# A change to a kernel

A Trainium2 kernel in raw Bass. Each change is traced through the code before it is run; then its result is given, and at the end why.

## The inputs

From the reference program:

~~~python
D_MODEL = 1024
BATCH = 1
SEQ = 512
DEPTH = 1
D_MIX = D_MODEL
D_ATTN = D_MIX // 2
D_LRU = D_MIX - D_ATTN
HEAD_DIM = 64
N_ATTN_HEADS = D_ATTN // HEAD_DIM
N_LRU_BLOCKS = 8
LRU_BLOCK = D_LRU // N_LRU_BLOCKS
CONV_WIDTH = 4
LRU_C = 8.0
Q_BLOCK = 128
N_GROUPS = 4
EXPERTS_PER_GROUP = 4
N_EXPERTS = N_GROUPS * EXPERTS_PER_GROUP
TOP_K_IN_GROUP = 2
D_EXPERT = D_MODEL // 2
LN_EPS = 1e-5
RMS_EPS = 1e-6
NEG_INF = -1e30
DEEPNORM_ALPHA = (2.0 * DEPTH) ** 0.25
DEEPNORM_BETA = (8.0 * DEPTH) ** -0.25
D_IN = 3 * D_ATTN + N_ATTN_HEADS + 2 * D_LRU
_first_inputs = first_inputs
_narrow_inputs = first_inputs
GRID_W = 64
CTX_LEN = 256
NA_HEADS = 8
NA_WIN_R = 8
NA_WIN_C = 16
GQA_HEADS = 8
GQA_KV_HEADS = 2
ROPE_THETA = 10000.0
N_EXPERTS_2 = 32
TOP_K = 4
D_FF = D_MODEL
SWIGLU_LIMIT = 7.0
SWIGLU_ALPHA = 1.702
EXPERT_BLOCK = 128
NORM_EPS = 1e-6
NA_WIDTH = NA_HEADS * HEAD_DIM
GQA_WIDTH = GQA_HEADS * HEAD_DIM
GQA_KV_WIDTH = GQA_KV_HEADS * HEAD_DIM
def setup_inputs(seed=0):
    out = dict(first_inputs(seed))
    for name, value in second_inputs(seed + 1).items():
        if name != "x":
            out[name + "_2"] = value
    return out
def setup_inputs(seed=0):
    import zlib
    import numpy as np
    out = dict(_drawn_inputs(seed))
    spreads = {}
    factors = {'ctx_2': 6.953,
     'c_ctx_2': 2.818,
     'b_mod_2': 8.0,
     'g_pre_mix_2': 8.0,
     'g_post_mix_2': 8.0,
     'g_pre_ffn_2': 8.0,
     'g_post_ffn_2': 28.038,
     'rpb_2': 51.382,
     'g_qnorm_2': 8.0,
     'g_knorm_2': 8.0,
     'b_router_2': 47.466,
     'b_gu_2': 43.319,
     'b_dn_2': 64.0}
    for name, (base, spread) in spreads.items():
        noise = np.random.default_rng([zlib.crc32(name.encode()), seed]).standard_normal(out[name].shape)
        drawn = base * np.exp(spread * noise) if base else spread * noise
        out[name] = __import__('jax').numpy.asarray(drawn.astype(out[name].dtype))
    for name, factor in factors.items():
        out[name] = (out[name] * factor).astype(out[name].dtype)
    return out
~~~

## The kernel

This version passes the check below. Parts that the changes do not touch are left out, as marked.

~~~python
from collections import namedtuple
from contextlib import ExitStack, contextmanager
import concourse.bass as bass
from concourse import mybir
F32 = mybir.dt.float32
F32R = mybir.dt.float32r
I32 = mybir.dt.int32
U32 = mybir.dt.uint32
ALU = mybir.AluOpType
ACT = mybir.ActivationFunctionType
AX = mybir.AxisListType
P = 128
D = 1024
KD = D // P
T = 512
TT = T // P
CTX = 256
TC = CTX // P
HD = 64
NH = 8
DA = 512
# ... lines 22 to 24 left out
HI_SLOTS = 3
# ... lines 26 to 45 left out
    before = nc.snapshot_sems()
# ... lines 47 to 62 left out
    s.after, s.offset, s.ahead, s.ahead_landed = after, offset, 0, ()
    s.raw = pieces([k.ring[:, i, :] for i in range(slots)], split)
    s.lo = pieces([k.ring_lo[:, i, :] for i in range(slots)], split)
    s.hi = pieces([k.hi_ring[:, i, :] for i in range(HI_SLOTS)] + list(more_hi), split)
# ... lines 67 to 74 left out
    dst = s.raw[c % slots]
    if len(src.shape) == 3:
        dst = dst.rearrange("p (a b) -> p a b", a=src.shape[1])
# ... lines 78 to 113 left out
def chunk_halves(pe, k, s, c, width, per=0, j=0):
    pe.wait_ge(s.lo_made, per * j + c + 1)
    hi = s.hi[c % len(s.hi)].rearrange("p (a b) -> p a b", b=width)
    lo = s.lo[c % len(s.lo)].rearrange("p (a b) -> p a b", b=width)
    return hi, lo
NBIAS = 6 * KD
COLUMNS = {}
def column_rows(a):
    rows = [("conv_w", a["conv_w"].rearrange("o w (j p) -> (o w j) p", p=P)),
            ("conv_b", a["conv_b"].rearrange("o (j p) -> (o j) p", p=P)),
            ("b_rg", a["b_rg"].rearrange("o (j p) -> (o j) p", p=P)),
            ("b_ig", a["b_ig"].rearrange("o (j p) -> (o j) p", p=P)),
            ("lam", a["lru_lambda"].rearrange("o (j p) -> (o j) p", p=P)),
            ("g_lru", a["g_lru"].rearrange("o (j p) -> (o j) p", p=P)),
# ... lines 128 to 133 left out
    at = 0
# ... lines 135 to 139 left out
    at = COLUMNS[name][0] + j
# ... lines 141 to 144 left out
class Modulation:
# ... lines 146 to 158 left out
    def load(self, pool, c):
        slot, n = self.place[c], self.use(c)
        if n:
            pool.wait_ge(self.s.acc, [b for b in range(c) if self.place[b] == slot][-1] + 1)
        _, w, _, piece = self.jobs[c // KD][0:4]
# ... lines 164 to 179 left out
    def sum(self, k, pe, jobs):
        for i in jobs:
            pe.wait_ge(self.s.acc, KD * (i + 1))
            if i >= 2:
                pe.wait_ge(self.s.reduced, i - 1)
            for kd in range(KD):
                bank = k.psum[:, self.pairs[i % 2] + kd // 4, P * (kd % 4):P * (kd % 4) + P]
                ins = pe.transpose(bank, self.acc[i % NACC][:, kd * P:(kd + 1) * P], k.ident[:])
            ins.then_inc(self.s.summed, 1)
    def put(self, k, dve, jobs):
        for i in jobs:
# ... lines 191 to 193 left out
            pair = k.psum[:, self.pairs[i % 2]:self.pairs[i % 2] + 2, :].rearrange("p b (m n) -> p (b m) n", n=P)
# ... lines 195 to 210 left out
    def copy_rows(self, k, act):
        n = len(self.jobs)
        act.wait_ge(self.s.rows_turned, 1)
        act.activation(k.arena[0:n * KD, ROWS_AT:ROWS_AT + P], k.psum[0:n * KD, 6, 0:P], ACT.Copy).then_inc(self.s.rows_made, 1)
    def store_rows(self, k, sp):
        for i, job in enumerate(self.jobs):
            k.mod_stores += 1
            sp.dma_start(job[7].rearrange("o (k p) -> (o k) p", p=P),
                         k.arena[i * KD:(i + 1) * KD, ROWS_AT:ROWS_AT + P]).then_inc(k.mod_stored, 16)
ZEROS_AT = 24596
DECAY_AT = 3
def first_in(nc, k, a, xn, u, chunks, whole, ada, acc, later, held):
    rows, nrows = column_rows(a)
    outs = [(n, use, i) for n, ch in enumerate(chunks) for use in ch["uses"]
            for i in range(TT if use["kind"] == "T" else 2)]
    after = [sum(o[0] <= n for o in outs) for n in range(len(chunks))]
    at = k.small
# ... lines 228 to 234 left out
    turned, bias_turned = k.psum[:, 0, 0:nrows], k.psum[:, 1, 0:2 * NBIAS]
    direct = [k.psum[:, i, 0:KD] for i in range(2)]
    zeros = k.arena[0:1, ZEROS_AT:ZEROS_AT + RPB_PAD]
    PAIRS, TURN = (2, 4), (6, 7, 2, 3, 4, 5, 6, 7)
    with stage(nc) as ctx:
        s = sems(nc, ctx, "in1", "loaded", "made", "cols_turned", "copied", "sig", "done", "silu", "zero", "padded", "ready",
# ... lines 241 to 280 left out
        def _(pool):
            link = chain(pool, s.done)
            link(pool.memset(k.ident[:], 0.0))
            pool.affine_select(out=k.ident[:], in_=k.ident[:], compare_op=ALU.not_equal, fill=1.0, base=0,
                               pattern=[[-1, P]], channel_multiplier=1).then_inc(s.made, 1)
# ... lines 286 to 305 left out
            for c in range(len(mod.place)):
                if c == mod.early:
                    pool.wait_ge(s.turned, KD)
                mod.load(pool, c)
        @block.tensor
        def _(pe):
# ... lines 312 to 325 left out
            def turn_x(i):
                for t in range(TT):
                    ins = pe.transpose(k.psum[:, TURN[i], t * P:(t + 1) * P], xn[:, t, i * P:(i + 1) * P], k.ident[:])
                ins.then_inc(s.turned, 1)
            pe.wait_ge(s.loaded, 16 * (len(rows) + 2))
            pe.wait_ge(s.made, 1)
# ... lines 332 to 345 left out
            for kk in range(KD):
                if kk < 2:
                    pe.wait_ge(s.whole, kk + 1)
# ... lines 349 to 380 left out
        def _(act):
# ... lines 382 to 386 left out
            act.activation(k.silu[:], k.cols[:, COLUMNS["c1"][0]:COLUMNS["c1"][0] + 3 * KD], ACT.Sigmoid).then_inc(s.sig, 1)
# ... lines 388 to 393 left out
            for i in range(KD):
                act.wait_ge(s.turned, i + 1)
                if i >= 2:
                    act.wait_ge(s.u_lo, i - 1)
                act.activation(whole[i % 2], k.psum[:, TURN[i], :], ACT.Identity, bias=k.mod["sh1"][:, i:i + 1],
                               scale=k.mod["sc1"][:, i:i + 1]).then_inc(s.whole, 1)
                act.wait_ge(s.whole, i + 1)
                act.activation(u[0][:, i, :], whole[i % 2], ACT.Copy).then_inc(s.u_hi, 1)
# ... lines 402 to 415 left out
        def _(dve):
# ... lines 417 to 437 left out
            def put(i, name, extra):
                pair = k.psum[:, PAIRS[i]:PAIRS[i] + 2, :].rearrange("p b (m n) -> p (b m) n", n=P)
                dve.wait_ge(s.summed, i + 1)
                dve.tensor_reduce(total[i], pair, AX.X, ALU.add).then_inc(s.reduced, 1)
# ... lines 442 to 457 left out
            dve.tensor_copy(k.cols[:], turned).then_inc(s.copied, 1)
# ... lines 459 to 466 left out
            for t in range(TT):
                dve.tensor_scalar(xn[:, t, :], k.x[:, t, :], aggr[:, t, 0:1], rstd[:, t:t + 1],
                                  ALU.subtract, ALU.mult).then_inc(s.normed, 1)
# ... lines 470 to 479 left out
            for i in range(KD):
                dve.wait_ge(s.u_hi, i + 1)
                dve.tensor_tensor(u[1][:, i, :], whole[i % 2], u[0][:, i, :].bitcast(F32), ALU.subtract).then_inc(s.u_lo, 1)
# ... lines 483 to 494 left out
def normalise(nc, k, name, src, ntt, width, dst, centre, eps, gain=None, bias=None, store=None, gate=None):
    halves = width // 512
    with stage(nc) as ctx:
        s = sems(nc, ctx, name, "rows", "chain", "ready", "root", "done", "stored")
        at = k.small
# ... lines 500 to 584 left out
def gates_and_lru(nc, k, a, u, z, rest, small, cumulate, xb, gb, xc, r, ig, gl, out, fixed, mod_rows, mod):
# ... lines 586 to 588 left out
    with stage(nc) as ctx:
# ... lines 590 to 600 left out
        e, y, y2, log, turned = (small[:, 32 * i:32 * i + 32] for i in range(5))
# ... lines 602 to 606 left out
        def slot(n):
# ... lines 608 to 611 left out
        def _(pool):
# ... lines 613 to 627 left out
            pool.memset(fixed.parts[64:P].bitcast(F32), 0.0).then_inc(s.fixed, 1)
# ... lines 629 to 633 left out
        def _(sp):
# ... lines 635 to 642 left out
            def load_mod(n):
# ... lines 644 to 646 left out
                sp.dma_start(k.ring[:, slot(n), :], a["w_mod_2"][0, kd * P:(kd + 1) * P, c * CHUNK:(c + 1) * CHUNK]
                             ).then_inc(mod_landed[slot(n)], 16)
# ... lines 649 to 657 left out
        def _(dve):
            link = chain(dve, s.chain)
            def convolve(pair):
                for tap in (2, 1, 0):
                    for j in (2 * pair, 2 * pair + 1):
                        if tap == 2:
                            dve.wait_ge(s.taps, j + 1)
                        else:
                            dve.wait_ge(s.conv, 6 * pair + 2 * (2 - tap) + j % 2 - 1)
# ... lines 667 to 679 left out
            dve.wait_ge(s.turned, 1)
            link(dve.tensor_reduce(by_tile(turned), k.psum[:, 7, :].rearrange("p (t g m) -> p t m g", t=TT, g=GROUPS)[:, :, 0:NH, :],
                                   AX.X, ALU.add))
            dve.scalar_tensor_tensor(out=e, in0=turned, scalar=-1.0, in1=turned, op0=ALU.mult, op1=ALU.max).then_inc(s.absolute, 1)
# ... lines 684 to 688 left out
            for group in range(3):
                dve.tensor_tensor(padded[:, :, 32 * group:32 * group + NH], by_tile(turned), by_tile(log),
                                  ALU.subtract).then_inc(s.logged, 1)
# ... lines 692 to 705 left out
            dve.tensor_tensor(rest, summed, fixed.parts[0:NF].bitcast(F32), ALU.subtract).then_inc(s.part_rest, 1)
# ... lines 707 to 713 left out
        def _(pe):
            def modulate(n):
                c, kd = mod_chunks[n]
                if n >= 2:
                    pe.wait_ge(mod_landed[slot(n)], 16 * ((n - 2) // MOD_SLOTS + 1))
# ... lines 719 to 749 left out
            ins.then_inc(s.turned, 1)
# ... lines 751 to 761 left out
        def _(act):
# ... lines 763 to 795 left out
            act.activation(fixed.parts[0:NF], summed, ACT.Copy).then_inc(s.part_hi, 1)
# ... lines 797 to 800 left out
            act.activation(fixed.parts[32:32 + NH], rest[32:32 + NH], ACT.Copy).then_inc(s.part_hi, 1)
# ... lines 802 to 804 left out
            for b in range(CHUNK // 512):
                act.activation(mod_rows[32 * b:32 * b + 2, 0:512], k.psum[32 * b:32 * b + 2, 4, :], ACT.Copy)
            act.wait_ge(s.mod_used, len(mod_chunks))
            for b in (0, 1):
                act.activation(mod_rows[32 * b:32 * b + 2, 512:1024], k.psum[32 * b:32 * b + 2, 5, :], ACT.Copy)
def attend(nc, k, name, spec, probs, turned, make, first=(), ahead=()):
# ... lines 811 to 820 stand in the diff
        return (u - 4) // 2, (u - 4) % 2
    def leaving(u):
        return (u - 8) // TILES if u >= 8 and u % TILES == 0 and u < NU + 5 else None
    at, m = {}, len(first)
    for u in range(STEPS):
        if 2 <= u <= NU + 1:
            for i in range(len(parts(u - 2))):
                at["p", u - 2, i] = m
                m += 1
        for i in range(len(spec.late.get(u, ()))):
            at["l", u, i] = m
            m += 1
    needed = {}
    for u, groups in spec.late.items():
        for i, group in enumerate(groups):
            needed[group["by"]] = max(needed.get(group["by"], 0), at["l", u, i] + 1)
    logits = k.psum[:, 0:4, :].rearrange("p (b a) n -> p b (a n)", b=2)
    with stage(nc) as ctx:
        s = sems(nc, ctx, name, "scored", "biased", "max_ready", "exp_done", "inverted", "scaled", "turned", "rounded",
                 "split", "mixed", "out_hi", "out_lo")
        hooks = make(nc, ctx)
        neg_max, total, inverse = k.small[:, 0:2], k.small[:, 8:12], k.small[:, 16:20]
        block = ctx.enter_context(nc.Block())
        load_ahead(nc, k, block, name, ahead)
# ... lines 845 to 848 left out
        def bank(m, n):
            return k.psum[:, 4 + m % 2, 0:n]
        @block.gpsimd
        def _(pool):
            hooks.pool(pool)
        @block.tensor
        def _(pe):
            def fill(m, srcs):
                if m >= 2:
                    pe.wait_ge(s.split, m - 1)
                for i, src in enumerate(srcs):
                    ins = pe.transpose(k.psum[:, 4 + m % 2, i * P:(i + 1) * P], src, k.ident[:])
                ins.then_inc(s.turned, 1)
            def score(u):
                h, t = u // TILES, u % TILES
                if t == 0:
                    hooks.queries_ready(pe, h)
                if u in needed:
                    pe.wait_ge(s.split, needed[u])
                if u == 0 and first:
                    pe.wait_ge(s.split, len(first))
                if u >= 2:
                    pe.wait_ge(s.exp_done, u - 1)
                for cols, lhs, rhs, start, stop in spec.products(h, t):
                    ins = pe.matmul(logits[:, u % 2, cols], lhs, rhs, start=start, stop=stop)
                ins.then_inc(s.scored, 1)
            def turn_probs(u):
                pe.wait_ge(s.scaled, u + 1)
                for i, (g0, g1) in enumerate(parts(u)):
                    fill(at["p", u, i], [probs[u % 3][:, g * P:(g + 1) * P] for g in range(g0, g1)])
            def mix(pair, half):
                h = pair // 2
                last = 2 * pair + 1
                if half == 0:
                    pe.wait_ge(s.split, at["p", last, len(parts(last)) - 1] + 1)
                    if pair == 0:
                        hooks.values_ready(pe)
                    if pair % 2 == 0 and h >= 2:
                        pe.wait_ge(s.out_hi, h - 1)
                        if spec.splits:
                            pe.wait_ge(s.out_lo, h - 1)
                entries = spec.mix(h, pair % 2)
                middle = (len(entries) + 1) // 2
# ... lines 892 to 897 stand in the diff
                    ins = pe.matmul(dst, v_lo, p_hi, start=False, stop=n == len(entries) - 1)
                ins.then_inc(s.mixed, 1)
            for m, group in enumerate(first):
                fill(m, group["src"])
            for u in range(STEPS):
                if u < NU:
                    score(u)
                if 2 <= u <= NU + 1:
# ... lines 906 to 908 left out
                for i, group in enumerate(spec.late.get(u, ())):
                    fill(at["l", u, i], group["src"])
        @block.scalar
        def _(act):
            def rounded(m, dst, src):
                act.wait_ge(s.turned, m + 1)
                act.activation(dst, src, ACT.Copy).then_inc(s.rounded, 1)
            def exp(u):
                act.wait_ge(s.max_ready, u + 1)
                if u >= 3:
                    act.wait_ge(s.turned, at["p", u - 3, len(parts(u - 3)) - 1] + 1)
                if u >= 4:
                    act.wait_ge(s.inverted, u - 3)
                n = spec.n(u % TILES)
# ... lines 923 to 925 left out
            for m, group in enumerate(first):
                rounded(m, group["hi"], bank(m, group["hi"].shape[-1]))
            for u in range(STEPS):
                if 2 <= u <= NU + 1:
                    v = u - 2
                    if v >= 4 and v % 2 == 0:
# ... lines 932 to 938 stand in the diff
                for i, group in enumerate(spec.late.get(u, ())):
                    if group["after"]:
                        act.wait_ge(s.scored, group["after"])
                    rounded(at["l", u, i], group["hi"], bank(at["l", u, i], group["hi"].shape[-1]))
                hooks.act_step(act, u, s)
                if leaving(u) is not None:
                    h = leaving(u)
                    act.wait_ge(s.mixed, 4 * h + 4)
                    dst, rows = spec.out(h)[0], spec.out(h)[2]
                    act.activation(dst, k.psum[rows, 6 + h % 2, :], ACT.Copy).then_inc(s.out_hi, 1)
        @block.vector
        def _(dve):
            def rest(m, dst, src, half):
                dve.wait_ge(s.rounded, m + 1)
                dve.tensor_tensor(dst, src, half.bitcast(F32), ALU.subtract).then_inc(s.split, 1)
            def find_max(u):
                h, t = u // TILES, u % TILES
                dve.wait_ge(s.scored, u + 1)
                if spec.bias is not None:
                    part, bias = spec.bias(logits[:, u % 2, :], h, t)
# ... lines 959 to 962 left out
                dve.tensor_reduce(neg_max[:, u % 2:u % 2 + 1], logits[:, u % 2, 0:spec.n(t)], AX.X, ALU.max,
# ... lines 964 to 969 left out
            def scale(u):
                part = probs[u % 3][:, 0:spec.n(u % TILES)]
# ... lines 972 to 974 left out
            for m, group in enumerate(first):
                rows = group["rows"]
                rest(m, group["lo"], k.psum[rows, 4 + m % 2, 0:group["lo"].shape[-1]], group["hi"][rows])
            for u in range(STEPS):
                if u < NU:
                    find_max(u)
                if 1 <= u <= NU:
                    invert(u - 1)
                    scale(u - 1)
                if 2 <= u <= NU + 1:
# ... lines 985 to 990 stand in the diff
                    m, rows = at["l", u, i], group["rows"]
                    rest(m, group["lo"], k.psum[rows, 4 + m % 2, 0:group["lo"].shape[-1]], group["hi"][rows])
                hooks.dve_step(dve, u, s)
                if spec.splits and leaving(u - 1) is not None:
                    h = leaving(u - 1)
                    out_hi, out_lo, rows = spec.out(h)
                    dve.wait_ge(s.out_hi, h + 1)
                    dve.tensor_tensor(out_lo, k.psum[rows, 6 + h % 2, :], out_hi.bitcast(F32), ALU.subtract).then_inc(s.out_lo, 1)
def forgetting_attention(nc, k, a, q, kf, v, o, fixed, mod_rows, bias_rows, following, raw):
    keys = k.ring_lo[:, 0:2, :].rearrange("p a n -> p (a n)").rearrange("p (s j n) -> p s j n", s=2, j=4)
    k_hi, k_lo = keys[:, 0], keys[:, 1]
    values = k.ring_lo[:, 2:4, :].rearrange("p a n -> p (a n)").rearrange("p (s b n) -> p s b n", s=2, b=TT)
    v_hi, v_lo = values[:, 0], values[:, 1]
    padded = fixed.padded
    probs, turned = probabilities(k)
# ... lines 1006 to 1011 stand in the diff
        q_hi, q_lo = padded[:, h % 2, 0, t * P:n], padded[:, h % 2, 1, t * P:n]
        key_hi, key_lo = k_hi[:, h // 2, 0:n], k_lo[:, h // 2, 0:n]
        return [(cols, fixed.neg[:, h, :], fixed.parts[:, 0:n], True, False), (cols, q_hi, key_hi, False, False),
                (cols, q_lo, key_hi, False, False), (cols, q_hi, key_lo, False, False),
                (last, fixed.ident, fixed.causal, False, True)]
    def mix(h, pair):
        cols = slice(P * (h // 2), P * (h // 2) + P)
        return [(v_hi[:, b, cols], v_lo[:, b, cols], b, int(b > 2 * pair), 2) for b in range(2 * pair + 2)]
    def out(h):
        rows = slice(HD * (h % 2), HD * (h % 2) + HD)
        return o[rows, h // 2, :], None, rows
    spec.products, spec.mix, spec.out = products, mix, out
    def make(nc, ctx):
        s = sems(nc, ctx, "fap", "k_hi", "k_lo", "v_hi", "v_lo", "q_hi", "q_lo", "rows_loaded", "gain_loaded", "row",
                 "rows_made", "rows_stored", "w_landed")
        hooks = Parts()
        def halves(h, which):
            rows = slice(HD * (h % 2), HD * (h % 2) + HD)
            return padded[rows, h % 2, which, :], q[rows, h // 2, :]
# ... lines 1031 to 1074 left out
        def q_lo(dve, h):
            dve.wait_ge(s.q_hi, h + 1)
            dst, src = halves(h, 1)
            dve.tensor_tensor(dst, src, halves(h, 0)[0].bitcast(F32), ALU.subtract).then_inc(s.q_lo, 1)
        def key_hi(act, j):
            act.activation(k_hi[:, j, :], kf[:, j, :], ACT.Copy).then_inc(s.k_hi, 1)
        def key_lo(dve, j):
            dve.wait_ge(s.k_hi, j + 1)
            dve.tensor_tensor(k_lo[:, j, :], kf[:, j, :], k_hi[:, j, :].bitcast(F32), ALU.subtract).then_inc(s.k_lo, 1)
        def value_hi(act, i):
            act.activation(v_hi[:, 2 * i:2 * i + 2, :], v[:, 2 * i:2 * i + 2, :], ACT.Copy).then_inc(s.v_hi, 1)
        def value_lo(dve, i):
            dve.wait_ge(s.v_hi, i + 1)
            dve.tensor_tensor(v_lo[:, 2 * i:2 * i + 2, :], v[:, 2 * i:2 * i + 2, :],
                              v_hi[:, 2 * i:2 * i + 2, :].bitcast(F32), ALU.subtract).then_inc(s.v_lo, 1)
# ... lines 1090 to 1118 left out
        hooks.values_ready = lambda pe: pe.wait_ge(s.v_lo, 2)
        return hooks
    attend(nc, k, "fa", spec, probs, turned, make)
def block_one_mixer(nc, k, a):
# ... lines 1123 to 1131 left out
    arena = k.arena
# ... lines 1133 to 1136 left out
    def area(first, n, cols, dtype=F32):
# ... lines 1138 to 1144 left out
    def put_f(dst, j0, offset=0, scale=1.0):
# ... lines 1146 to 1167 left out
    fixed.parts, fixed.third = tail[:, 1024:1024 + T], k.hi_ring[:, 0, 1024:1024 + T]
# ... lines 1169 to 1177 left out
    halves = [k.hi_ring[:, i, :].rearrange("p (j n) -> p j n", n=T) for i in range(3)] + [area(12288, 4, T, F32R)]
# ... lines 1179 to 1181 left out
    branches.whole = [x[:, j, :] for x in (o, lru) for j in range(4)]
    branches.gain = [col(k, name, j) for name in ("g_attn", "g_lru") for j in range(4)]
    branches.parts = (lru, o)
# ... lines 1185 to 1189 left out
    rows = [k.rows[:, 0, :]] + [k.ring[:, 4 + i // 2, D * (i % 2):D * (i % 2) + D] for i in range(4)]
# ... lines 1191 to 1204 left out
def project_and_normalise(nc, k, name, first, mixed, weights, tmp, upper, lower, last, rows, routers, xn, u):
    W = sum(ws.shape[1] for ws, _ in routers)
    router, bias = router_weights(k, W), router_bias(k, W)
    at = k.small
# ... lines 1209 to 1212 left out
    hi, lo, raw = weights
    two = lambda t: x_rows(k.psum[:, 2 * (t % 2):2 * (t % 2) + 2, :])
    x_rows = lambda ap: ap.rearrange("p a n -> p (a n)")
    with stage(nc) as ctx:
        s = sems(nc, ctx, name, "rows", "router", "last", "w_hi", "w_lo", "multiplied", "emptied", "chain", "squared1", "inverted1",
# ... lines 1218 to 1221 left out
        def _(sp):
            if first:
                sp.dma_start(k.pair[0:4 * KD, 0, 0:P], first.columns[1]).then_inc(s.columns, 16)
            if last is not None:
                sp.dma_start(raw[3].rearrange("p (a b) -> p a b", a=last.shape[1]), last).then_inc(s.last, 16)
# ... lines 1227 to 1241 left out
        def _(pe):
# ... lines 1243 to 1286 left out
            def turn_tile(t):
# ... lines 1288 to 1293 left out
                ins.then_inc(s.turned, 1)
# ... lines 1295 to 1311 left out
        def _(act):
# ... lines 1313 to 1317 left out
            def put(t):
                act.wait_ge(s.turned, t + 1)
# ... lines 1320 to 1347 left out
            if first:
                for kk in range(KD):
                    if kk % 2 == 0:
                        act.activation(hi[kk // 2], raw[kk // 2], ACT.Copy).then_inc(s.w_hi, 1)
                    act.activation(mixed[0][kk], first.whole[kk], ACT.Copy, scale=first.gain[kk]).then_inc(s.m_hi, 1)
# ... lines 1353 to 1359 left out
            for c in range(upper, 4):
                if c == 3 and last is not None:
                    act.wait_ge(s.last, 16)
                act.activation(hi[c], raw[c], ACT.Copy).then_inc(s.w_hi, 1)
# ... lines 1364 to 1402 left out
        def _(dve):
# ... lines 1404 to 1470 left out
            if first:
                for kk in range(KD):
                    if kk % 2 == 0:
                        c = kk // 2
                        dve.wait_ge(s.w_hi, c + 1)
                        dve.tensor_tensor(lo[c], raw[c], hi[c].bitcast(F32), ALU.subtract).then_inc(s.w_lo, 1)
                    dve.wait_ge(s.m_hi, kk + 1)
                    dve.scalar_tensor_tensor(out=mixed[1][kk], in0=first.whole[kk], scalar=first.gain[kk],
                                             in1=mixed[0][kk].bitcast(F32), op0=ALU.mult, op1=ALU.subtract).then_inc(s.m_lo, 1)
# ... lines 1480 to 1488 left out
            for c in range(lower, 4):
                if c >= upper:
                    dve.wait_ge(s.w_hi, c - upper + 1)
                dve.tensor_tensor(lo[c], raw[c], hi[c].bitcast(F32), ALU.subtract).then_inc(s.w_lo, 1)
# ... lines 1493 to 1504 left out
def route(nc, k, name, experts, top, groups, m):
# ... lines 1506 to 1514 left out
    with stage(nc) as ctx:
# ... lines 1516 to 1519 left out
        at = [0]
# ... lines 1521 to 1626 left out
        def _(dve):
# ... lines 1628 to 1710 left out
            for t in range(TT):
                for r in range(top):
                    pair = t * top + r
# ... lines 1714 to 1738 left out
    rows = w[bass.ds(e, 1)].rearrange(m.row_view, p=P)
# ... lines 1740 to 1744 left out
def experts(nc, k, name, m, ending):
# ... lines 1746 to 1756 left out
    at = [0]
    def take(n, rounded=False, rows=P):
        at[0] += n
        return (k.arena_r if rounded else k.arena)[0:rows, at[0] - n:at[0]]
    def tiles(n, rounded=False):
# ... lines 1762 to 1786 left out
    with stage(nc) as ctx:
# ... lines 1788 to 1794 left out
        PAIRS = (R.max_items - 1) // 2
# ... lines 1796 to 1866 left out
        def _(pe):
# ... lines 1868 to 1884 left out
            def up(p, half, c0, per, j, before=None):
                for i in range(KD // KPC):
# ... lines 1887 to 1895 left out
                    for kk in range(KPC):
                        kd = KPC * i + kk
                        for b in range(BANKS):
                            out = k.psum[:, UP + BANKS * half + b, :]
                            cols = slice(512 * b, 512 * b + 512)
# ... lines 1901 to 2041 left out
        def _(dve):
# ... lines 2043 to 2046 left out
            def lo_x(j, p):
# ... lines 2048 to 2051 left out
                dve.tensor_tensor(part, banks, turned_banks(x_hi[p], KD)[0].bitcast(F32), ALU.subtract).then_inc(s.x_lo, 1)
            def lo_h(j):
                dve.wait_ge(s.h_hi, j + 1)
                part, banks = turned_banks(h_lo, FK)
                dve.tensor_tensor(part, banks, turned_banks(h_hi, FK)[0].bitcast(F32), ALU.subtract).then_inc(s.h_lo, 1)
# ... lines 2057 to 2072 left out
            def silu_up(j, used):
# ... lines 2074 to 2077 left out
                dve.sem_inc(s.h_part, 1)
            dve.sem_inc(ss.chunk_used, FIRST)
            if biased:
# ... lines 2081 to 2087 left out
                dve.tensor_tensor(bias_hl[32:64, :], bias_raw[32:64, :], bias_hl[32:64, :].bitcast(F32),
                                  ALU.subtract).then_inc(s.bias_lo, 1)
# ... lines 2090 to 2145 left out
    at = k.small
# ... lines 2147 to 2158 left out
        for i, (_, kind) in enumerate(con.chunks):
# ... lines 2160 to 2180 left out
        for i, (src, _) in enumerate(con.chunks):
# ... lines 2182 to 2286 left out
def combine_and_store(nc, k, y, gain_dram, gate_dram, out, finished, *rest):
# ... lines 2288 to 2294 left out
    HALF = D // 2
    def sync(sp, chunks):
# ... lines 2297 to 2301 left out
        for t in range(TT):
            for h in range(2):
                cols = slice(HALF * h, HALF * h + HALF)
                sp.wait_ge(s.done, 2 * t + h + 1)
                sp.dma_start(out[t * P:(t + 1) * P, cols], k.x[:, t, cols]).then_inc(s.stored, 16)
# ... lines 2307 to 2322 left out
    def vector(dve):
# ... lines 2324 to 2328 left out
        def apply(t):
# ... lines 2330 to 2332 left out
            for h in range(2):
                x, cols = k.x[:, t, HALF * h:HALF * h + HALF], slice(HALF * h, HALF * h + HALF)
                dve.tensor_tensor(x, x, total[:, t, cols], ALU.add).then_inc(s.done, 1)
# ... lines 2336 to 2348 left out
def context_tiles(k, a):
    c = Parts()
    c.src = a["ctx_2"].rearrange("o (t p) d -> p (o t) d", p=P)
    c.rows = k.arena[:, 16384:16384 + TC * D].rearrange("p (t d) -> p t d", t=TC)
    c.turned = k.arena[:, 19456:19456 + KD * CTX].rearrange("p (k n) -> p k n", k=KD)
# ... lines 2354 to 2357 left out
    KEYS = T + CTX
    ka = k.arena[:, 16384:16384 + 4 * KEYS].rearrange("p (j n) -> p j n", j=4)
    va = k.arena[:, 19456:19456 + (TT + TC) * DA].rearrange("p (t n) -> p t n", t=TT + TC)
# ... lines 2361 to 2386 left out
KV = 128
# ... lines 2388 to 2390 left out
def constants():
# ... lines 2392 to 2396 left out
    sees = [c >= q - 8, c >= q + 8, (c >= q - 8) & (c <= q + 7), c <= q - 9, c >= q + 8, c <= q + 7]
# ... lines 2398 to 2402 left out
    at = k.ring[:, 4:6, :].rearrange("p a n -> p (a n)")
    n = NH * GRID_H * 48
    return at[:, 0:n], at[:, n + P:n + P + 16 * STRIPS]
def bias_table(nc, k, table, copies):
    flat, mask = bias_rows_of(k)
    rows = flat.rearrange("p (m c) -> p m c", c=48)
# ... lines 2409 to 2414 left out
    with stage(nc) as ctx:
        s = sems(nc, ctx, "rpb", "flip", "rounded", "multiplied", "put")
# ... lines 2417 to 2424 left out
        def _(pe):
            pe.wait_ge(s.flip, 2)
            pe.wait_ge(s.rounded, 2)
# ... lines 2428 to 2436 left out
        def _(act):
            act.activation(ident_r, k.ident[:], ACT.Copy).then_inc(s.rounded, 1)
            act.activation(mask_r, mask, ACT.Copy).then_inc(s.rounded, 1)
# ... lines 2440 to 2449 left out
def second_in(nc, k, a, xn, u, chunks, qb, kb, tables, ahead):
# ... lines 2451 to 2456 left out
    after = [sum(o[0] <= n for o in outs) for n in range(len(chunks))]
# ... lines 2458 to 2464 left out
    whole = k.pair
# ... lines 2466 to 2468 left out
    with stage(nc) as ctx:
        s = sems(nc, ctx, "in2", "multiplied", "emptied", "turned", "whole", "u_hi", "u_lo", "rot_loaded", "q_mean", "q_root",
# ... lines 2471 to 2492 left out
        def _(pe):
            def turn_x(i):
                if i >= 2:
                    pe.wait_ge(s.whole, i - 1)
                for t in range(TT):
                    ins = pe.transpose(k.psum[:, 4 + i % 2, t * P:(t + 1) * P], xn[:, t, i * P:(i + 1) * P], k.ident[:])
                ins.then_inc(s.turned, 1)
# ... lines 2500 to 2532 left out
        def _(act):
            def put_x(i):
                act.wait_ge(s.turned, i + 1)
# ... lines 2536 to 2538 left out
                act.activation(out, psum, ACT.Identity, bias=k.mod["sh1_2"][:, i:i + 1],
                               scale=k.mod["sc1_2"][:, i:i + 1]).then_inc(s.whole, 1)
                act.wait_ge(s.whole, i + 1)
                act.activation(u[0][:, i, :], whole[:, i % 2, :], ACT.Copy).then_inc(s.u_hi, 1)
# ... lines 2543 to 2571 left out
        def _(dve):
            link = chain(dve, s.chain)
            def mean_of(src, n, mean, made):
# ... lines 2575 to 2578 left out
                dve.reciprocal(mean, mean).then_inc(made, 1)
# ... lines 2580 to 2600 left out
            for i in range(KD):
                dve.wait_ge(s.u_hi, i + 1)
                dve.tensor_tensor(u[1][:, i, :], whole[:, i % 2, :], u[0][:, i, :].bitcast(F32), ALU.subtract).then_inc(s.u_lo, 1)
            make_lo(dve, k, ss, 1)
            make_lo(dve, k, ss, 2)
            for n in range(len(chunks)):
# ... lines 2607 to 2620 left out
                if n == K_SCALE:
                    dve.wait_ge(s.k_root, 1)
                    scale_heads(kb, 2, k_rstd, g_k, 1.0, 0, TT + TC)
                if n == K_ROTATE:
                    for t in range(TT):
                        rotate(kb, 2, t)
                    dve.sem_inc(s.rotated, 1)
def to_grid(out, psum):
    return (out.rearrange("p (g r c) -> p r g c", g=TT, r=GRID_H), psum.rearrange("p (r g c) -> p r g c", r=GRID_H, g=TT))
def from_grid(out, psum):
# ... lines 2631 to 2638 stand in the diff
    k_hi, k_lo = keys[:, 0], keys[:, 1]
    values = k.ring_lo[:, 3:6, :].rearrange("p a n -> p (a n)").rearrange("p (s b n) -> p s b n", s=2, b=TT + TC)
    v_hi, v_lo = values[:, 0], values[:, 1]
    table = k.arena[:, 10240:10240 + NH * STRIPS * P].rearrange("p (h w n) -> p h w n", h=NH, w=STRIPS)
    padded = k.arena_r[:, 2048:4096].rearrange("p (b s n) -> p b s n", b=2, s=2)
    probs, turned = probabilities(k)
    spec = Parts()
# ... lines 2646 to 2651 stand in the diff
        q_hi, q_lo = padded[:, h % 2, 0, t * P:(t + 1) * P], padded[:, h % 2, 1, t * P:(t + 1) * P]
        pieces = [(0, T, KEYS), (CTX, near[t][0] * P, near[t][0] * P + 2 * P)]
        if len(near[t]) == 3:
            pieces.append((CTX + 2 * P, near[t][2] * P, near[t][2] * P + P))
        made = []
        for at, c0, c1 in pieces:
            cols = slice(at, at + c1 - c0)
            key_hi, key_lo = k_hi[:, h // 2, c0:c1], k_lo[:, h // 2, c0:c1]
            made += [(cols, q_hi, key_hi, True, False), (cols, q_lo, key_hi, False, False), (cols, q_hi, key_lo, False, True)]
        return made
    def bias(logits, h, t):
        part = logits[:, CTX:CTX + len(near[t]) * P].rearrange("p (w n) -> p w n", n=P)
        first, step = [(0, 3), (1, 1), (2, 1), (4, 1)][t]
        return part, table[:, h, first:first + (len(near[t]) - 1) * step + 1:step, :]
    def mix(h, pair):
        cols = slice(P * (h // 2), P * (h // 2) + P)
        tiles = (2 * pair, 2 * pair + 1)
# ... lines 2669 to 2675 stand in the diff
        return oat[0][rows, h // 2, :], oat[1][rows, h // 2, :], rows
    spec.products, spec.bias, spec.mix, spec.out = products, bias, mix, out
    def make(nc, ctx):
        s = sems(nc, ctx, "nap", "zeroed", "k_hi", "k_lo", "v_hi", "v_lo", "q_hi", "q_lo")
        hooks = Parts()
        def halves(h, which):
            rows = slice(HD * (h % 2), HD * (h % 2) + HD)
            return padded[rows, h % 2, which, :], qa[rows, h // 2, :]
        def pool(pool):
            for b in range(2):
                rows = slice(HD * (1 - b), HD * (1 - b) + HD)
                pool.memset(padded[rows, b, :, :].bitcast(F32), 0.0).then_inc(s.zeroed, 1)
        def q_hi(act, h):
            dst, src = halves(h, 0)
            act.activation(dst, src, ACT.Copy).then_inc(s.q_hi, 1)
        def q_lo(dve, h):
            dve.wait_ge(s.q_hi, h + 1)
            dst, src = halves(h, 1)
            dve.tensor_tensor(dst, src, halves(h, 0)[0].bitcast(F32), ALU.subtract).then_inc(s.q_lo, 1)
        def key_hi(act, j):
            act.activation(k_hi[:, j, :], ka[:, j, :], ACT.Copy).then_inc(s.k_hi, 1)
        def key_lo(dve, j):
            dve.wait_ge(s.k_hi, j + 1)
            dve.tensor_tensor(k_lo[:, j, :], ka[:, j, :], k_hi[:, j, :].bitcast(F32), ALU.subtract).then_inc(s.k_lo, 1)
        def value_hi(act, i):
            act.activation(v_hi[:, 2 * i:2 * i + 2, :], va[:, 2 * i:2 * i + 2, :], ACT.Copy).then_inc(s.v_hi, 1)
        def value_lo(dve, i):
            dve.wait_ge(s.v_hi, i + 1)
            dve.tensor_tensor(v_lo[:, 2 * i:2 * i + 2, :], va[:, 2 * i:2 * i + 2, :],
                              v_hi[:, 2 * i:2 * i + 2, :].bitcast(F32), ALU.subtract).then_inc(s.v_lo, 1)
# ... lines 2706 to 2736 left out
        hooks.values_ready = lambda pe: pe.wait_ge(s.v_lo, 3)
        return hooks
    attend(nc, k, "na", spec, probs, turned, make)
def grouped_attention(nc, k, a, qr, kr, kvb, obt):
    KEYS = T + CTX
    k_hi, k_lo = (k.arena_r[:, c:c + 2 * KEYS].rearrange("p (g n) -> p g n", g=2) for c in (10240, 11776))
# ... lines 2743 to 2752 stand in the diff
        dst, rows = queries[:, h % 2, :], slice(HD, P)
        return dict(src=[qr[:, t, h].rearrange("p w d -> p (w d)") for t in range(TT)], hi=dst, lo=dst[rows], rows=rows,
                    by=TT * h, after=TT * (h - 1) if h >= 2 else 0)
    def products(h, t):
        q, g = queries[:, h % 2, t * P:(t + 1) * P], h // 4
        made = []
        for c0, c1 in ((0, 512), (512, KEYS)):
            made += [(slice(c0, c1), q, k_hi[:, g, c0:c1], True, False), (slice(c0, c1), q, k_lo[:, g, c0:c1], False, True)]
# ... lines 2761 to 2768 stand in the diff
    def keys(g):
        made = []
        for b0, b1 in ((0, 4), (4, 6)):
            cols = slice(b0 * P, b1 * P)
            made.append(dict(src=[kr[:, b, g].rearrange("p w d -> p (w d)") for b in range(b0, b1)],
                             hi=k_hi[:, g, cols], lo=k_lo[:, g, cols], rows=slice(0, P), by=4 * TT * g, after=0))
        return made
    spec.products, spec.mix, spec.out = products, mix, out
    spec.late = {TT * h - 3: [asked(h)] for h in range(1, NH)}
    spec.late[6], spec.late[10] = keys(1)[0:1], keys(1)[1:2]
    first = [*keys(0), asked(0)]
    def make(nc, ctx):
        s = sems(nc, ctx, "gqp", "v_hi", "v_lo")
        hooks = Parts()
        def act_step(act, u, main):
            if u < 2:
                act.activation(v_hi[:, :, :, u], v, ACT.Copy).then_inc(s.v_hi, 1)
# ... lines 2786 to 2792 stand in the diff
        hooks.queries_ready = lambda pe, h: None
        hooks.values_ready = lambda pe: pe.wait_ge(s.v_lo, 2)
        return hooks
    attend(nc, k, "gq", spec, probs, turned, make, first=first,
           ahead=[*(column_chunk(a[n][0], 512 * h, 512) for h in range(2) for n in ("w_out_a_2", "w_out_b_2")),
                  *(k.branch_gates[0, 512 * h:512 * h + 512, :].rearrange("(k p) n -> p k n", p=P) for h in range(2))])
def merge(nc, k, branches, gate_b, fourth, zt, following):
    gates = (k.ring[:, 4:6, :].rearrange("p a (k n) -> p (a k) n", n=T), gate_b)
    hi = [k.hi_ring[:, i, :] for i in range(HI_SLOTS)] + [fourth]
    raw, lo = [k.ring[:, i, :] for i in range(4)], [k.ring_lo[:, i, :] for i in range(4)]
    with stage(nc) as ctx:
# ... lines 2804 to 2827 left out
        def _(act):
            def z_hi(f):
                act.wait_ge(s.z, f + 1)
                out, whole = from_grid(zt[0][:, f, :], gates[0][:, f, :])
                act.activation(out, whole, ACT.Copy).then_inc(s.z_hi, 1)
            def next_hi(c):
                act.wait_ge(s.multiplied, 4 * c + 4)
                act.wait_ge(next_landed[c], 16)
                act.activation(hi[c], raw[c], ACT.Copy).then_inc(s.next_hi, 1)
            for c in range(4):
                act.activation(hi[c], raw[c], ACT.Copy).then_inc(s.w_hi, 1)
# ... lines 2839 to 2847 left out
        def _(dve):
            def lower(c):
                dve.wait_ge(s.w_hi, c + 1)
                dve.tensor_tensor(lo[c], raw[c], hi[c].bitcast(F32), ALU.subtract).then_inc(s.w_lo, 1)
# ... lines 2852 to 2861 left out
            def z_lo(f):
                dve.wait_ge(s.z_hi, f + 1)
                out, whole = from_grid(zt[1][:, f, :], gates[0][:, f, :])
# ... lines 2865 to 2889 left out
def block_two_mixer(nc, k, a):
    def area(first, n, cols, dtype=F32):
# ... lines 2892 to 2895 left out
    KEYS = T + CTX
    ka, va, kvb = area(16384, 4, KEYS), area(19456, TT + TC, DA), area(22528, TT + TC, 2 * KV)
    qa, qb = area(0, 4, T), area(2048, TT, DA)
    def use_f(dst, j0, first, uu, tokens, scale=1.0):
# ... lines 2900 to 2944 left out
    rows = [k.arena[:, 20480 + D * i:20480 + D * (i + 1)] for i in range(4)]
# ... lines 2946 to 2951 left out
def block_two_moe(nc, k, a, out):
    k.route.max_items = 47
    w_gu = a["w_gu_2"][0]
    m = Experts(width=1024, experts=32, top=4, gate=(w_gu, 0), up=(w_gu, 1024), down=a["w_dn_2"][0],
                row_view="a (k p) n -> p (a k) n", bias=[a["b_gu_2"][0], a["b_dn_2"][0]], down_bias=2048, swiglu=True,
                whole=(), x=k.xn_dram, y=k.y_dram, context=None, split=2)
# ... lines 2958 to 2960 left out
def program(nc, a, out):
    with ExitStack() as ctx:
# ... lines 2963 to 2969 left out
        k.hi_plain, k.hi_ring = sb_twice("hi_ring", [P, HI_SLOTS, CHUNK])
        k.x = sb("x", [P, TT, D])
        k.ident, k.ones, k.before, k.causal = (sb(n, [P, P]) for n in ("ident", "ones", "before", "causal"))
        k.neg_sel = sb("neg_sel", [P, NH, P])
        k.iota, k.token, k.half_row = sb("iota", [P, P]), sb("token", [P, TT]), sb("half_row", [64, 1])
        k.rows = sb("rows", [P, 2, D])
        k.pair = sb("pair", [P, 2, 512])
        k.small = sb("small", [P, 128])
        k.cols = sb("cols", [P, column_rows(a)[1]])
# ... lines 2979 to 2985 left out
        k.arena, k.arena_r = sb_twice("arena", [P, ARENA])
# ... lines 2987 to 2990 left out
        k.route.last, k.route.weight = sb("last", [P, 1], I32), sb("weight", [P, TT, 4])
# ... lines 2992 to 2997 left out
        k.xn_dram = nc.dram_tensor("xn_dram", (T, D), F32).ap()
        k.y_dram = nc.dram_tensor("y_dram", (4 * T + P, D), F32).ap()
# ... lines 3000 to 3026 left out
~~~

## The check

Each version is built for the chip and then run in the instruction-level simulator with its race detector on. The run must end, and the outputs must be finite and agree with the reference within bounds. A version can fail by a data race, a semaphore race, a deadlock, NaN or inf, wrong values, a read of memory that it has not written, or a refusal by the build. The simulator fills memory that was never written with NaN and refuses most reads of bytes that still belong to an earlier tile.

## Change 1, to the kernel above

~~~diff
--- before.py
+++ after.py
@@ -811,10 +811,12 @@
     HEADS, TILES = NH, TT
     NU = HEADS * TILES
     STEPS = NU + 6
-    hi, lo = turned
+    hi, lo, plain = turned
     def parts(u):
         blocks = spec.n(u % TILES) // P
         return [(g, min(g + 4, blocks)) for g in range(0, blocks, 4)]
+    def whole(g):
+        return g >= spec.whole
     def mixing(u):
         if u < 4 or u > NU + 3:
             return None
@@ -892,6 +894,9 @@
                 for n in (range(middle) if half == 0 else range(middle, len(entries))):
                     v_hi, v_lo, slot, e0, e1 = entries[n]
                     dst = k.psum[:, 6 + h % 2, 256 * (pair % 2) + e0 * P:256 * (pair % 2) + e1 * P]
+                    if whole(slot):
+                        ins = pe.matmul(dst, v_hi, plain[:, pair % 2, slot, e0 * P:e1 * P], start=n == 0, stop=n == len(entries) - 1)
+                        continue
                     p_hi, p_lo = (x[:, pair % 2, slot, e0 * P:e1 * P] for x in (hi, lo))
                     pe.matmul(dst, v_hi, p_hi, start=n == 0, stop=False)
                     pe.matmul(dst, v_hi, p_lo, start=False, stop=False)
@@ -932,7 +937,7 @@
                         act.wait_ge(s.mixed, v - 2)
                     for i, (g0, g1) in enumerate(parts(v)):
                         m = at["p", v, i]
-                        dst = hi[:, (v // 2) % 2, g0:g1, (v % 2) * P:(v % 2 + 1) * P]
+                        dst = (plain if whole(g0) else hi)[:, (v // 2) % 2, g0:g1, (v % 2) * P:(v % 2 + 1) * P]
                         rounded(m, dst, bank(m, (g1 - g0) * P).rearrange("p (g n) -> p g n", n=P))
                 if u < NU:
                     exp(u)
@@ -985,6 +990,10 @@
                     v = u - 2
                     for i, (g0, g1) in enumerate(parts(v)):
                         m = at["p", v, i]
+                        if whole(g0):
+                            dve.wait_ge(s.rounded, m + 1)
+                            dve.sem_inc(s.split, 1)
+                            continue
                         dst, half = (x[:, (v // 2) % 2, g0:g1, (v % 2) * P:(v % 2 + 1) * P] for x in (lo, hi))
                         rest(m, dst, bank(m, (g1 - g0) * P).rearrange("p (g n) -> p g n", n=P), half)
                 for i, group in enumerate(spec.late.get(u, ())):
@@ -1006,6 +1015,7 @@
     spec = Parts()
     spec.n = lambda t: (t + 1) * P
     spec.splits, spec.bias, spec.late = False, None, {}
+    spec.whole = SLOTS_OF
     def products(h, t):
         n = (t + 1) * P
         cols, last = slice(0, n), slice(n - P, n)
@@ -2631,8 +2641,9 @@
     return (out.rearrange("p (r g c) -> p g r c", r=GRID_H, g=TT), psum.rearrange("p (g r c) -> p g r c", g=TT, r=GRID_H))
 SLOTS_OF = 6
 def probabilities(k):
-    turned = k.hi_ring.rearrange("p a n -> p (a n)").rearrange("p (s b g n) -> p s b g n", s=2, b=2, g=SLOTS_OF)
-    return [k.rows[:, 0, :], k.rows[:, 1, :], k.pair.rearrange("p a n -> p (a n)")], (turned[:, 0], turned[:, 1])
+    turned, plain = (t.rearrange("p a n -> p (a n)").rearrange("p (s b g n) -> p s b g n", s=2, b=2, g=SLOTS_OF)
+                     for t in (k.hi_ring, k.hi_plain))
+    return [k.rows[:, 0, :], k.rows[:, 1, :], k.pair.rearrange("p a n -> p (a n)")], (turned[:, 0], turned[:, 1], plain[:, 0])
 def neighbour_attention(nc, k, a, qa, ka, va, oat):
     KEYS = T + CTX
     keys = k.ring_lo[:, 0:3, :].rearrange("p a n -> p (a n)").rearrange("p (s j n) -> p s j n", s=2, j=4)
@@ -2646,6 +2657,7 @@
     near = [(0, 1), (0, 1, 2), (2, 3, 1), (2, 3)]
     held = [(0, 1, 2), (2, 3, 1)]
     spec.n = lambda t: CTX + len(near[t]) * P
+    spec.whole = 4
     spec.splits = True
     spec.late = {}
     def products(h, t):
@@ -2669,7 +2681,7 @@
         made = []
         for slot, b in enumerate((TT, TT + 1, *held[pair])):
             sees = [e for e in range(2) if b >= TT or b in near[tiles[e]]]
-            made.append((v_hi[:, b, cols], v_lo[:, b, cols], slot, sees[0], sees[-1] + 1))
+            made.append(((va if slot >= spec.whole else v_hi)[:, b, cols], v_lo[:, b, cols], slot, sees[0], sees[-1] + 1))
         return made
     def out(h):
         rows = slice(HD * (h % 2), HD * (h % 2) + HD)
@@ -2743,10 +2755,12 @@
     queries = k.arena_r[:, 13312:13312 + 1024].rearrange("p (b n) -> p b n", b=2)
     values = k.arena_r[:, 0:3072].rearrange("p (s b g w d) -> p s b g w d", s=2, b=TT + TC, g=2, w=2)
     v_hi, v_lo = values[:, 0], values[:, 1]
+    v_whole = k.arena[:, 0:3072].rearrange("p (s b g w d) -> p s b g w d", s=2, b=TT + TC, g=2, w=2)[:, 1]
     v = kvb[:, :, KV:].rearrange("p b (g d) -> p b g d", d=HD)
     probs, turned = probabilities(k)
     spec = Parts()
     spec.n = lambda t: KEYS
+    spec.whole = 4
     spec.splits = True
     spec.bias = None
     def asked(h):
@@ -2761,8 +2775,8 @@
         return made
     def mix(h, pair):
         g = h // 4
-        return [(v_hi[:, b, g].rearrange("p w d -> p (w d)"), v_lo[:, b, g].rearrange("p w d -> p (w d)"), b, 0, 2)
-                for b in range(TT + TC)]
+        return [((v_whole if b >= spec.whole else v_hi)[:, b, g].rearrange("p w d -> p (w d)"),
+                 v_lo[:, b, g].rearrange("p w d -> p (w d)"), b, 0, 2) for b in range(TT + TC)]
     def out(h):
         rows = slice(HD * (h % 2), HD * (h % 2) + HD)
         return obt[0][rows, h // 2, :], obt[1][rows, h // 2, :], rows
@@ -2786,7 +2800,9 @@
         def dve_step(dve, u, main):
             if u < 2:
                 dve.wait_ge(s.v_hi, u + 1)
-                dve.tensor_tensor(v_lo[:, :, :, u], v, v_hi[:, :, :, u].bitcast(F32), ALU.subtract).then_inc(s.v_lo, 1)
+                split = slice(0, spec.whole)
+                dve.tensor_copy(v_whole[:, spec.whole:, :, u], v[:, spec.whole:])
+                dve.tensor_tensor(v_lo[:, split, :, u], v[:, split], v_hi[:, split, :, u].bitcast(F32), ALU.subtract).then_inc(s.v_lo, 1)
         hooks.sync, hooks.pool = None, lambda pool: None
         hooks.act = hooks.dve = lambda eng: None
         hooks.act_step, hooks.dve_step = act_step, dve_step
~~~

### Trace

**Step 1, the hunks in order.**
- `attend` head: unpacks `hi, lo, plain` and adds `whole(g)`, meaning `g >= spec.whole`.
- `mix`: a whole slot issues one matmul from `v_hi` and `plain` into banks 6 and 7, in place of three.
- ACT: the turned probabilities of a whole group go to `plain`, still incrementing `rounded`.
- DVE: a whole group waits on `rounded`, then runs `dve.sem_inc(s.split, 1)`, with no subtraction.
- `forgetting_attention`: `spec.whole = SLOTS_OF`.
- `probabilities`: adds an F32 view of the hi ring.
- Neighbour: `spec.whole = 4`, and the slot-4 stationary comes from `va`.
- Grouped: `v_whole` is an F32 view of the lo half of the values. `mix` uses it for b = 4, 5. `dve_step` copies those blocks and restricts the subtraction to 0..3.

**Step 2, shape of the views.** The ring holds 3 × 2048 = 6144 columns, and 2·2·6·256 = 6144. `plain[:, 0]` covers the bytes of `turned[:, 0]`, the old hi half. `sb_twice("hi_ring", ...)` supplies both names. No bytes are added, and all callers shown pass the three-tuple on to `attend`.

**Step 3, does a group ever straddle the limit?** `parts` gives (0,4), (4,n).
- Forgetting: n is 1..4 blocks and whole is 6, so never.
- Neighbour: blocks for t = 0..3 are 4, 5, 5, 4, so t = 1 and t = 2 have (4,5).
- Grouped: six blocks, giving (0,4) and (4,6).

Since whole = 4, testing `g0` classifies every slot in its group correctly.

**Step 4, is slot 4 in the neighbour part read where nothing wrote it?** For pair 0, `held[0]` = (0,1,2), so slot 4 is b = 2. It is absent from `near[0]` and present in `near[1]`, so e0 = 1 and e1 = 2. ACT for v = 1 wrote plain slot 4, columns 128:256. For pair 1, slot 4 is b = 1, present only in `near[2]`, so e0 = 0 and e1 = 1. ACT for v = 2 wrote columns 0:128 of buffer 1. The read and written columns coincide.

**Step 5, operands and accumulation.** The new matmul reads F32 on both sides: `va` or `v_whole`, and `plain`. The destination is 128 or 256 fp32 columns, inside one bank. Whole entries have n = 4 (neighbour) or n = 4, 5 (grouped), so `start=n == 0` is always false for them; entry 0 is a split entry and still clears the bits. The final entry carries stop and sets `ins`, so `ins.then_inc(s.mixed, 1)` is attached to the last matmul. Full fp32 products keep at least the accuracy of the three rounded products. Values are safe.

**Step 6, reuse of `plain` and of the turning banks by ACT.** ACT keeps `act.wait_ge(s.mixed, v - 2)` before writing the buffer for `(v // 2) % 2`. The bytes are those of the old hi slots, so the write-after-read order is unchanged. PE begins a pair after `split` reaches `at["p", last, ...] + 1`. A whole group's increment follows a wait on `rounded >= m + 1`, which is ACT's completion increment, so the `plain` write precedes that read.

**Step 7, can the new `sem_inc` arrive before an older subtraction finishes?** In grouped attention let m - 1 be part (0,4) and m be part (4,6). DVE runs `rest(m-1)`, incrementing `split` on completion, then waits `rounded >= m + 1` and runs `sem_inc`. ACT can finish m while DVE subtracts m - 1, since `fill(m)` needs only `split >= m - 1`. PE's `fill(m+1)` waits for `split >= m` and rewrites bank 4 + (m-1)%2, which `rest(m-1)` reads. If `sem_inc` fired at dispatch, that wait could be met early. The Trainium skill's PSUM page warns that a sequencer instruction's increment waits only for dispatch of earlier work, not for completion. The printed lines do not say how `sem_inc` is lowered. The passing code puts `dve.sem_inc(s.rotated, 1)` behind `rotate(kb, 2, t)`, but the body of `rotate` is left out, so this does not prove ordering. The suspicion remains open and is the largest one.

**Step 8, counts of `split`.** Every m still has exactly one increment: subtraction, late group or `sem_inc`. For grouped, `first` contributes 3 and each unit 2. `fill(m)` needs m - 1, as before. In the neighbour part a (4,5) group contributes one. No wait lacks an increment, so no deadlock comes from a missing one.

**Step 9, grouped values.** `v_whole[:, 4:, :, u]` has shape [128, 2, 2, 64], as has `v[:, 4:]`. For u = 0 and 1 both copies of w are written. The region is the old v_lo of blocks 4, 5, so no foreign bytes are touched. The restricted subtraction writes blocks 0..3 and touches nothing the copy touched. The copy carries no increment, but `s.v_lo` is incremented by the next DVE instruction. The Trainium skill's PSUM page describes the VectorE queue as strict FIFO, and its Vector page has the next operation start after the previous pipe empties unless it is not held. The later increment should therefore cover the copy. `values_ready` waits for 2, reached after u = 1. The first mix comes at about u = 4.

**Step 10, lifetime of `va`.** `va` occupies arena columns 19456:22528 and was formerly last read by `value_lo`. PE now reads b = 1 and 2, columns 19968:20992, up to the last head. Printed writes during the neighbour stage include:
- `padded` at 2048:4096;
- keys and values in `ring_lo`;
- probabilities in rows and pair;
- `oat`.

The table at 10240 lies below `ka` for six strips. The placement of `oat` stands in left-out lines. If it overlapped 19968:20992, head outputs would race with these reads. No printed line places it there. `rows` at 20480 belongs to the later projection. The call printed passes no `ahead`, so no prefetch reaches `va` from there.

**Step 11, forecast.** Shapes, counts, written extents and accumulation flags close. Two points rest on unseen facts: the ordering of `sem_inc` behind the previous subtraction, and the place of `oat`. The riskiest new access is PE's read of `plain` slots 4 and 5, closed by `dve.wait_ge(s.rounded, m + 1)` before the increment. With no certain fault in the printed lines, a pass is somewhat more likely; a race through `split` or over `va` is the main alternative.

Verdict before the run: it passes the check (chance of passing: 60 in 100).

### Result

The version failed with a semaphore race.

~~~text
SemaphoreRace: PE (I-7200) waits for semaphore $116 na_split >= 2, which can be met by DVE (I-8202) (incremented it to 2) and also by DVE (I-8204) (incremented it to 3): on hardware the wait may pass after either.
~~~

## Trying a fix

Step 7 found this. In the neighbour part, `rest(1)` is I-8202 and makes `split` 2; I-8204 is the `sem_inc` of group m = 2; PE's wait for 2 is `fill(3)`. The increment needs DVE to wait first until `split` counts the m earlier groups.

~~~diff
--- before.py
+++ after.py
@@ -993,4 +993,5 @@
                         if whole(g0):
                             dve.wait_ge(s.rounded, m + 1)
+                            dve.wait_ge(s.split, m)
                             dve.sem_inc(s.split, 1)
                             continue
~~~

Groups 0 to m - 1 add exactly m increments, all issued by DVE before this wait, so it cannot deadlock, and the `sem_inc` now follows every subtraction that PE's waits count. The totals stay as they were. What remains is a hidden fault: likely the left-out place of `oat` against PE's late reads of `va`, or the grouped copy that has no increment of its own. A pass is still more likely. Chance of passing: 77 in 100.

The patched version failed with a data race.

~~~text
RaceCondition: Single-core race (core 0)
READ(sb_arena) without proper synchronization with prior op WRITE(sb_arena_r_51) which is DVE instruction #1026, but this READ is only synchronized with DVE instructions through #1025.
Prior Instruction I-8626 : DVE TensorTensor wait:S[na_out_hi]>=7 out=[dt.float32r@sb_arena_r_51_set+19968:[[24832, 64], [1, 512]]] in=[dt.float32@psum_all_set+3072:[[4096, 64], [1, 512]], dt.float32@sb_arena_r_51_set+17920:[[24832, 64], [1, 512]]] op=AluOpType.subtract  update:S[na_out_lo]++1
Current Instruction I-7884 :  PE Matmult out=[dt.float32@psum_all_set+3840:[[4096, 128], [1, 128]]] in=[dt.float32@sb_hi_ring_set+2560:[[6144, 128], [1, 128]], dt.float32@sb_arena_set+20352:[[24832, 128], [1, 128]]] start_tensor_calc=False stop_tensor_calc=True tile_size=(128, 128) tile_position=(0, 0)  update:S[na_mixed]++1
~~~

### A second try, on top of the first

The `split` race is gone and the fault it hid, left open in step 10, shows. DVE I-8626, after `na_out_hi` >= 7, writes head 6's low output at 19968:20480. Its high operand starts at 17920, so the halves of `oat` likely start at 16384 and 18432. That write covers `va` block 1, as 19456 + 512 = 19968. PE I-7884 reads 20352 into bank 7 at offset 256: head 7, pair 1, slot 4, which the new `va` choice in `mix` takes from block 1. The bytes are really replaced, so waiting alone would lose the value. Block 1 must live elsewhere: block 3, at 20992:21504, has no printed reader once both its halves are made. Block 2, pair 0's slot 4, starts at 20480, beyond the output.

~~~diff
--- before.py
+++ after.py
@@ -2683,5 +2683,6 @@
         for slot, b in enumerate((TT, TT + 1, *held[pair])):
             sees = [e for e in range(2) if b >= TT or b in near[tiles[e]]]
-            made.append(((va if slot >= spec.whole else v_hi)[:, b, cols], v_lo[:, b, cols], slot, sees[0], sees[-1] + 1))
+            high = va[:, 3 if b == 1 else b, cols] if slot >= spec.whole else v_hi[:, b, cols]
+            made.append((high, v_lo[:, b, cols], slot, sees[0], sees[-1] + 1))
         return made
     def out(h):
@@ -2715,4 +2716,6 @@
         def value_lo(dve, i):
             dve.wait_ge(s.v_hi, i + 1)
+            if i == 2:
+                dve.tensor_copy(va[:, 3, :], va[:, 1, :])
             dve.tensor_tensor(v_lo[:, 2 * i:2 * i + 2, :], va[:, 2 * i:2 * i + 2, :],
                               v_hi[:, 2 * i:2 * i + 2, :].bitcast(F32), ALU.subtract).then_inc(s.v_lo, 1)
~~~

At i = 2 DVE has waited for `v_hi` >= 3, so ACT has finished reading block 3, and DVE's own read of it comes earlier if the calls ascend, as is likely, and is finished if a DVE wait that covers it falls between. The copy precedes the third `v_lo` increment, for which `values_ready` waits. Counts and space stay as they were. The risks are a left-out writer or reader of block 3 and a hidden fault in the grouped part; a pass is more likely. Chance of passing: 80 in 100.

The patched version passed the check.

The passing run confirms the two mends together; nothing was run on a chip. The wait cures the early increment. The copy cures the lost block and adds one DVE instruction; the change stays whole. Its order rests on the guess that left-out calls of `value_lo` ascend, with a DVE wait between that covers the earlier read, and its safety on left-out lines that must not touch block 3 afterwards. The try was wrong that waiting alone would lose the value. That holds for a read that waits for the write. By the printed lines the write could wait for the read: when DVE reaches head 6's low output it has already done its last `rest`, so a wait for `s.mixed` >= 32 there would let head 7 finish reading block 1 first. This was not run.

## Why change 1 failed

The deciding rule is in the first message, and the Trainium skill's PSUM page agrees: semaphore operations run on the sequencer, which waits for dispatch, not completion. An increment that a wait did not count is safe when ordered after the wait, or after the increments that it counted; the bare one was ordered after neither. Before the change every increment of `split` came from a subtraction's own completion. A chip could meet this fault. `fill(3)` writes bank 5 while `rest(1)` may still read it: overwritten data or a bank collision.

The second fault has another rule: a buffer may be reused once its last reader is done, and a change that adds a later reader lengthens its life. `va` used to die when `value_hi` and `value_lo` had split it, so head outputs could land on it. `mix` now reads it up to the last head. The write can wait for that new last read, or the value can be kept elsewhere; a read that waits for the write finds the bytes replaced.

The trace in hindsight. Step 7 built the right interleaving and then left it open: "The printed lines do not say how `sem_inc` is lowered." The PSUM page cited there classes semaphore operations as sequencer instructions, which was enough. Step 11 should have ranked this as the fault, not as an alternative to a pass.

Step 8 recounted one increment per m correctly, but totals say nothing about which increment meets a wait.

Step 5's "Values are safe" was too broad: the accumulation flags and the precision were sound, but for head 7 the bytes of `va` block 1 could already be replaced.

Step 9's conclusion held in the check: the second message counts DVE "instructions through #1025", so a later DVE completion covers the earlier ones. The drain is weak support for it, since the Vector page says that it is not a data-visibility fence. Both this copy and the one added in `value_lo` have no increment of their own, and the passing run accepted them.

Step 10 asked the right question about `va` and named the columns at risk. The placement of `oat` was left out, so it could not be settled by reading; the second run settled it against the change. It shows block 1 overwritten, while block 2 lies beyond that write.

To carry over. When a compute instruction's completion increment is replaced by a bare `sem_inc` to keep counts aligned, check whether the preceding compute increment on that semaphore can still be outstanding and whether any wait falls between the two values. When an operand is moved back to its source buffer, check what is written there after that buffer's former last read.
